# A change to a kernel

A Trainium2 kernel in raw Bass. Each change is traced through the code before it is run; then its result is given, and at the end why.

## The inputs

From the reference program:

~~~python
D_MODEL = 2048
BATCH = 1
SEQ = 256
DEPTH = 1
Q_BLOCK = 128
HEAD_WIDTH = 128
MLA_HEADS = (D_MODEL // 2) // HEAD_WIDTH
MLA_NOPE_DIM = 128
MLA_ROPE_DIM = 64
MLA_V_DIM = 128
MLA_QK_DIM = MLA_NOPE_DIM + MLA_ROPE_DIM
MLA_Q_RANK = 768
MLA_KV_RANK = 512
MLA_WIDTH = MLA_HEADS * MLA_V_DIM
FOX_HEADS = (D_MODEL // 2) // HEAD_WIDTH
FOX_HEAD_DIM = HEAD_WIDTH
FOX_WIDTH = FOX_HEADS * FOX_HEAD_DIM
D_MIX = MLA_WIDTH + FOX_WIDTH
ROPE_THETA = 10000.0
NORM_EPS = 1e-6
IN_SPLITS = (MLA_Q_RANK, MLA_KV_RANK, MLA_ROPE_DIM, MLA_WIDTH,
             FOX_WIDTH, FOX_WIDTH, FOX_WIDTH, FOX_HEADS, FOX_WIDTH)
D_IN = (MLA_Q_RANK + MLA_KV_RANK + MLA_ROPE_DIM + MLA_WIDTH
        + 4 * FOX_WIDTH + FOX_HEADS)
HEAD_DIM = 128
HEADS_PER_GROUP = 4
DILATED_GROUPS = ((128, 1), (512, 4), (2048, 16))
N_ATT_GROUPS = 3
N_ATT_HEADS = N_ATT_GROUPS * HEADS_PER_GROUP
ATT_WIDTH = N_ATT_HEADS * HEAD_DIM
ATT_OUT_WIDTH = HEADS_PER_GROUP * HEAD_DIM
ROPE_DIM = HEAD_DIM // 4
def setup_inputs(seed=0):
    out = dict(first_inputs(seed))
    for name, value in second_inputs(seed + 1).items():
        if name != "x":
            out[name + "_2"] = value
    return out
def setup_inputs(seed=0):
    import zlib
    import numpy as np
    out = dict(_drawn_inputs(seed))
    spreads = {}
    factors = {'g_q_latent': 8.0,
     'g_kv_latent': 5.775,
     'g_post': 3.767,
     'ffn1_norm_2': 3.575,
     'mix_norm_2': 2.919,
     'sg_ln_g_2': 6.772,
     'sg_ln_b_2': 30.933,
     'sg_b_2': 4.781,
     'ffn2_norm_2': 4.054,
     'b_forget': 57.032}
    for name, (base, spread) in spreads.items():
        noise = np.random.default_rng([zlib.crc32(name.encode()), seed]).standard_normal(out[name].shape)
        drawn = base * np.exp(spread * noise) if base else spread * noise
        out[name] = __import__('jax').numpy.asarray(drawn.astype(out[name].dtype))
    for name, factor in factors.items():
        out[name] = (out[name] * factor).astype(out[name].dtype)
    return out
~~~

## The kernel

This version passes the check below. Parts that the changes do not touch are left out, as marked.

~~~python
import itertools
import math
from contextlib import ExitStack
import concourse.bass as bass
from concourse import mybir
F32 = mybir.dt.float32
F32R = mybir.dt.float32r
I32 = mybir.dt.int32
ACT = mybir.ActivationFunctionType
ALU = mybir.AluOpType
AX = mybir.AxisListType
P = 128
D = 2048
SEQ = 256
HALVES = SEQ // P
W = 512
KD = D // P
CHUNKS = D // W
FF = 5632
KF = FF // P
FF_CHUNKS = FF // W
QUAD = 32
QUADS = P // QUAD
TURN = HALVES * W // QUADS
# ... lines 25 to 43 left out
SG_W = SG_GROUPS * P
# ... lines 45 to 49 left out
RING = 4
AHEAD = 3
G_D = KD // TILES
# ... lines 53 to 60 left out
FOURS = 2
FOUR_PARTS = ("four_left", "four_right", "outer", "inner")
def four(k):
    return [(part, k) for part in FOUR_PARTS]
CHUNK_ORDER = ([("left", k) for k in range(2, 7)] + four(0) + [("left", 7), ("right", 2)] + four(1)
               + [("right", k) for k in range(3, G_D)])
CHUNK_GROUPS = len(CHUNK_ORDER)
LAST_FOUR = max(o for o, (kind, _) in enumerate(CHUNK_ORDER) if kind == "inner")
# ... lines 69 to 79 stand in the diff
FFN_TURN = 2
FFN_TURNS = (FF_CHUNKS - 1) // FFN_TURN
# ... lines 82 to 93 left out
DOWN_ORDERS = [down_order(5, 7, 3), down_order(6, 4, 3)]
DOWN_LAST_FOUR = [max(o for o, (kind, _) in enumerate(order) if kind == "inner") for order in DOWN_ORDERS]
# ... lines 96 to 116 left out
CHUNK_LOADS = sum(kind not in SUM_KINDS for kind, _ in CHUNK_ORDER)
FFN_LOADS = sum(kind not in SUM_KINDS for kind, _ in FFN_ORDER)
LOADS_BEFORE = list(itertools.accumulate((kind not in SUM_KINDS for kind in KINDS), initial=0))
def kind_of(m):
    return KINDS[m] if m < ALL_GROUPS else None
# ... lines 122 to 125 left out
    while kind_of(m) in SUM_KINDS or load_index(m) != n:
# ... lines 127 to 133 left out
EX_MIX = EX_X1 + CHUNKS - 1
# ... lines 135 to 160 left out
    for _ in range(4):
# ... lines 162 to 170 left out
def outer_tiles(m):
    left, right = load_index(m) % RING, load_index(m + 1) % RING
    blocks = (TILES * left, TILES * right + 1)
    if blocks[0] < blocks[1]:
        return slice(blocks[0], blocks[1] + 1, blocks[1] - blocks[0]), 0
# ... lines 176 to 182 stand in the diff
        if self.turn is not None and self.adds.get(what):
            v = v + self.turn * (times * self.adds[what] // ring)
        return v
    def loop(self, engine, turns, adds):
        with engine.Fori(0, turns) as i:
            before = dict(self.n)
# ... lines 189 to 194 left out
        self.turn, self.adds = None, {}
def build(nc, x, positions, w_in, w_uq, w_ukv, b_forget, w_out, g_post, ffn1_w_gate_2, ffn1_w_up_2,
# ... lines 197 to 199 left out
    with ctx:
        LINE = 2048
        top = (nc.sbuf_base + LINE - 1) // LINE * LINE
        def place_at(name, shape, dt, offset):
            size = int(np_prod(shape[1:])) * 4
            assert offset + size <= nc.sbuf_usable_end, (name, offset + size, nc.sbuf_usable_end)
            return nc.alloc_sbuf_tensor_at(name, shape, dt, offset=offset), (offset + size + 31) // 32 * 32
        xres, top = place_at("xres", [P, HALVES, D], F32, top)
        act_hi, top = place_at("act_hi", [P, KD, SEQ], F32R, top)
        act_lo, top = place_at("act_lo", [P, KD, SEQ], F32R, top)
        raw, top = place_at("raw", [P, RING, TILES, W], F32, top)
        whi, top = place_at("whi", [P, RING, TILES, W], F32R, top)
        wlo, top = place_at("wlo", [P, RING, TILES, W], F32R, top)
        fix, top = place_at("fix", [P, 544], F32, top)
        ident, mla_mask, tri, inv_freq = fix[:, 0:128], fix[:, 128:384], fix[:, 384:512], fix[:, 512:544]
        gain_rows, top = place_at("gain_rows", [GAIN_ROWS, P], F32, top)
        gains, top = place_at("gains", [P, GAIN_ROWS], F32, top)
        stats, top = place_at("stats", [P, HALVES, 4, 6], F32, top)
        stats2, top = place_at("stats2", [P, HALVES, 4, 6], F32, top)
        moments, top = place_at("moments", [P, len(NORMS), HALVES, 2], F32, top)
        ms, top = place_at("ms", [P, len(NORMS), HALVES], F32, top)
        root, top = place_at("root", [P, len(NORMS), HALVES], F32, top)
        rs, top = place_at("rs", [P, len(NORMS), HALVES], F32, top)
        soft, top = place_at("soft", [P, 4, HALVES], F32, top)
        share, top = place_at("share", [P, 4, HALVES], F32, top)
        spare, top = place_at("spare", [P, HALVES], F32, top)
        ssq, top = place_at("ssq", [P, 3, HALVES], F32, top)
        region = top = (top + LINE - 1) // LINE * LINE
        lat, top = place_at("lat", [P, HALVES, LAT], F32, region)
        kv, top = place_at("kv", [P, HALVES, HEADS * 2 * P], F32, top)
        gpost = kv[:, 0, :]
        gate_tmp = kv[:, 1, 0:HALVES * W].rearrange("p (h n) -> p h n", h=HALVES)
        fox, top = place_at("fox", [P, HALVES, 3 * FOX], F32, top)
        o_sb, top = place_at("o_sb", [P, HALVES, D], F32, top)
        s1 = lat[:, 0, 0:384]
        pos_i, top = place_at("pos_i", [P, HALVES], I32, top)
        pos_f, top = place_at("pos_f", [P, HALVES], F32, top)
        angle, top = place_at("angle", [P, 4, HALVES, ROPE // 2], F32, top)
        krT_even = angle[:].rearrange("p a h d -> p (a h d)")
        forget, top = place_at("forget", [P, 8, HALVES, HEADS], F32, top)
        ncT, top = place_at("ncT", [HEADS, SEQ], F32, top)
        ones, top = place_at("ones", [P, P], F32, top)
        bfb, top = place_at("bfb", [P, HEADS], F32, top)
        q_at = (top + LINE - 1) // LINE * LINE
        q, top = place_at("q", [P, HALVES, HEADS * QK], F32, q_at)
        lat_hi, top = place_at("lat_hi", [P, 10, SEQ], F32R, top)
        lat_lo, top = place_at("lat_lo", [P, 10, SEQ], F32R, top)
        krT_odd_at = top
        o_hi, top = place_at("o_hi", [P, KD, SEQ], F32R, q_at)
        o_lo, top = place_at("o_lo", [P, KD, SEQ], F32R, top)
        nc_rows = [place_at(f"nc_rows{i}", [P, HEADS // 2, SEQ], F32, q_at + (12 + 16 * i) * SEQ * 4)[0] for i in range(2)]
        krT_odd, top = place_at("krT_odd", [P, SEQ], F32, max(top, krT_odd_at))
# ... lines 252 to 254 left out
        CHUNK = HALVES * W
        late = [place_at(f"late{i}", [P, CHUNK], F32, q_at + (12 + 4 * i) * 1024)[0] for i in range(5)]
# ... lines 257 to 264 left out
        fox_turned = o_sb[:, 0, FOX:FOX + CHUNK]
        fox_back = [o_sb[:, 1, FOX:FOX + CHUNK]] * 2 + [late[2][:], fox[:, 0, FOX:FOX + CHUNK]]
# ... lines 267 to 272 stand in the diff
        h_turned, _ = place_at("h_turned", [P, CHUNK], F32, h_turned)
        h_back, _ = place_at("h_back", [P, CHUNK], F32, h_back)
        four_hi, four_lo = (h[:, KF - 4 * FFN_FOURS // TILES:KF, :].rearrange("p k n -> p (k n)").rearrange(
            "p (q i n) -> p q i n", q=FFN_FOURS, i=4) for h in (h_hi, h_lo))
        early_tile = KF - 4 * FFN_FOURS // TILES - W // SEQ
        early_all, _ = place_at("early_all", [P, KF * SEQ // W + 1, W], F32, region + early_tile * SEQ * 4)
        early_sums = early_all[:, 0:KF * SEQ // W + 1:KF * SEQ // W, :]
        down_hi, down_lo = (a[:, KD - 2 * DOWN_FOURS:KD, :].rearrange("p k n -> p (k n)").rearrange(
            "p (q i n) -> p q i n", q=DOWN_FOURS, i=4) for a in (act_hi, act_lo))
        down_raw = h_sb[:].rearrange("p h n -> p (h n)").rearrange("p (q i n) -> p q i n", q=TILES, i=4)
# ... lines 283 to 289 stand in the diff
        merged_at = top
        merged_hi, top = place_at("merged_hi", [P, KD, SEQ], F32R, top)
        merged_lo, top = place_at("merged_lo", [P, KD, SEQ], F32R, top)
        qk2, top = place_at("qk2", [P, HALVES, 2 * ATT_W], F32, region)
        assert top == merged_at
        v2, top = place_at("v2", [P, HALVES, ATT_W], F32, top)
        u2, top = place_at("u2", [P, HALVES, SG_W], F32, top)
        vs2, top = place_at("vs2", [P, HALVES, SG_W], F32, top)
# ... lines 298 to 300 left out
        att_hi, top = place_at("att_hi", [P, PER_GROUP, SEQ], F32R, top)
        att_lo, top = place_at("att_lo", [P, PER_GROUP, SEQ], F32R, top)
        att_o, top = place_at("att_o", [P, HALVES, W], F32, top)
        s2_at = top
        s2, top = place_at("s2", [P, GROUPS_M, 384], F32, top)
        pt2_at = top
        pt2, top = place_at("pt2", [P, GROUPS_M, 384], F32, top)
        qkT2_at = top
        qkT2, top = place_at("qkT2", [P, 2 * SEQ], F32, top)
        wspT, top = place_at("wspT", [P, SG_GROUPS, P], F32, top)
        assert top == qkT2_at + 2 * CHUNK * 4
        merge_hi, _ = place_at("merge_hi", [P, FOURS, 4, P], F32R, qkT2_at)
        merge_lo, _ = place_at("merge_lo", [P, FOURS, 4, P], F32R, qkT2_at + CHUNK * 4)
        qkv_left, _ = place_at("qkv_left", [P, HALVES, W], F32, qkT2_at)
        qkv_right, _ = place_at("qkv_right", [P, HALVES, W], F32, qkT2_at + CHUNK * 4)
        qkv_hi, _ = place_at("qkv_hi", [P, FOURS, 4, P], F32R, s2_at - CHUNK * 4)
        qkv_lo, _ = place_at("qkv_lo", [P, FOURS, 4, P], F32R, pt2_at)
        mfix, top = place_at("mfix", [P, 832], F32, top)
        ln_gb, top = place_at("ln_gb", [P, 3 * HALVES * W], F32, top)
        ln_g, ln_b = ln_gb[:, 0:SG_W], ln_gb[:, SG_W:2 * SG_W]
# ... lines 321 to 327 left out
        mix_turned, _ = place_at("mix_turned", [P, CHUNK], F32, top_of_att + CHUNK * 4)
        turned_s, _ = place_at("turned_s", [P, CHUNK], F32, s2_at)
        back_s, _ = place_at("back_s", [P, CHUNK], F32, pt2_at)
# ... lines 331 to 336 left out
        first_rows, _ = place_at("first_rows", [P, CHUNK], F32, top_of_att)
        flat_vs = vs2[:].rearrange("p h n -> p (h n)")
        mix_back = ([flat_vs[:, i * CHUNK:(i + 1) * CHUNK] for i in range(3)]
# ... lines 340 to 343 left out
        acc = [ctx.enter_context(nc.psum_tensor(f"acc{i}", [P, HALVES, W], F32)) for i in range(2)]
        tr = [ctx.enter_context(nc.psum_tensor(f"tr{i}", [P, W], F32)) for i in range(2)]
        s_ps = ctx.enter_context(nc.psum_tensor("s_ps", [P, W], F32))
        o_ps = ctx.enter_context(nc.psum_tensor("o_ps", [P, W], F32))
        q1, q5, q6, q7 = s_ps, o_ps, tr[0], tr[1]
        def sem(name):
            return ctx.enter_context(nc.semaphore(name))
# ... lines 351 to 359 left out
        acc_free = [sem(f"acc_free{i}") for i in range(2)]
        chunk_ready = sem("chunk_ready")
        chunk_split = sem("chunk_split")
# ... lines 363 to 380 left out
        wsp_in, mfix_in, ln_in, gpost_in, gfinal_in = (sem("wsp_in"), sem("mfix_in"), sem("ln_in"),
# ... lines 382 to 385 left out
        vector_step = sem("vector_step")
        pool_step = sem("pool_step")
# ... lines 388 to 404 stand in the diff
        def _(sp):
            at = Place()
            def load(w, k, col, width=W, extra=None):
                n = load_index(at.n["group"])
# ... lines 409 to 416 stand in the diff
                cols = slice(col, col + main) if isinstance(col, int) else bass.ds(col, main)
                sp.dma_start(raw[:, slot, tiles, 0:main], rows[:, :, cols]).then_inc(raw_in[slot], 16)
# ... lines 419 to 474 left out
            def paired(w, left, right):
# ... lines 476 to 510 left out
        def _(pool):
            nc.gpsimd.memset(ones[:], 1.0).then_inc(ones_ready, 1)
            pool.wait_ge(group_used, G_D)
            pool.dma_start(bfb[:], b_forget[:, :].partition_broadcast(P)).then_inc(bias_in, 16)
            blocks = [d.rearrange("(a j) q r -> q j a r", a=QUADS) for d in turn_dram]
            def exchange(n, left, back, run=TURN):
                pool.wait_ge(turned, n + 1)
                pool.dma_start(turn_dram[n % 2][:, :, 0:run],
                               left.rearrange("p (q r) -> p q r", q=QUADS)).then_inc(turn_left, 16)
                pool.wait_ge(turn_left, 16 * (n + 1))
                if n:
                    pool.wait_ge(turn_landed, 16 * QUADS * n)
                if n == EX_FOX[1]:
                    pool.wait_ge(rows_copied, 4)
                if n == EX_PAIR[0]:
                    pool.wait_ge(rows_copied, 3)
                elif n in EX_PAIR:
                    pool.wait_ge(pair_copied, EX_PAIR.index(n))
                elif n in EX_LATE:
                    pool.wait_ge(pair_copied, PAIRS + EX_LATE.index(n))
# ... lines 531 to 556 stand in the diff
                exchange(EX_FOX[i], fox_turned, fox_back[i])
                exchange(EX_PAIR[i], pair_turned, pair_back, PAIR // QUADS)
            pool.wait_ge(forget_v, 5)
            pool.dma_start(nc_dram, ncT[:]).then_inc(nc_left, 16)
            pool.wait_ge(nc_left, 16)
            for part in range(2):
                pool.dma_start(nc_rows[part][:], nc_dram[part * (HEADS // 2):(part + 1) * (HEADS // 2), :]
                               .partition_broadcast(P)).then_inc(nc_landed, 16)
            for i in range(CHUNKS - 1):
                exchange(EX_LATE[i], late_turned, late_back, PAIR // QUADS)
                exchange(EX_O[i], o_turned, o_back)
            pool.wait_ge(values_done, 2 * HEADS)
            pool.dma_start(gpost[:], g_post[:, :].partition_broadcast(P)).then_inc(gpost_in, 16)
            ffn(FFN_AT[0], EX_FFN1, ffn1_w_gate_2, ffn1_w_up_2, 0)
# ... lines 571 to 586 stand in the diff
            for c in range(SG_W // W):
                cols = slice(c * W, (c + 1) * W)
                pool.wait_ge(ln_centred, c + 1)
                for half in range(HALVES):
# ... lines 591 to 594 left out
                    nc.gpsimd.tensor_tensor(vs2[:, half, cols], vs2[:, half, cols], ln_b[:, cols],
                                            ALU.add).then_inc(ln_done, 1)
# ... lines 597 to 607 left out
            pool.wait_ge(chunk_split, CHUNK_SPLITS)
            pool.dma_start(gfinal[:], final_norm_2[:, :].partition_broadcast(P)).then_inc(gfinal_in, 16)
        @block.tensor
        def _(pe):
            at = Place()
            at.n["post_hi"], chunks_split = POST_HI, [0]
            def groups(count, hi, lo, width=W, opening_from=None, between=None, ends_by_half=0):
                if at.n["unit"] >= 2:
                    pe.wait_ge(acc_free[at.n["unit"] % 2], at.target("unit", 0, 2, 2))
                if at.n["chunk"] and opening_from is None:
                    pe.wait_ge(chunk_split, at.target("chunk"))
                pair = acc[at.n["unit"] % 2]
# ... lines 620 to 652 left out
                for j in range(opens, count - ends_by_half):
# ... lines 654 to 659 left out
                    if opening_from == POST_OPENED and j % 2 == 0:
                        pe.wait_ge(chunk_split, chunks_split[0] + j // 2 + 1)
# ... lines 662 to 680 left out
            def paired(order, hi, lo, comb_hi, comb_lo, ends_by_half=0):
                left, right = acc[at.n["unit"] % 2], acc[(at.n["unit"] + 1) % 2]
                pe.wait_ge(acc_free[at.n["unit"] % 2], at.target("unit", 0, 2, 2))
                pe.wait_ge(chunk_split, at.target("chunk"))
# ... lines 685 to 694 left out
                def products(kind, k, m):
                    if kind == "left":
                        return plain(left, k)
                    if kind == "right":
                        return plain(right, k)
                    if kind == "four_left":
# ... lines 701 to 707 stand in the diff
                opened_banks, uses = [], {}
                for o, (kind, k) in enumerate(order):
                    for bank, _, _, _ in products(kind, k, first_group + o):
                        uses[str(bank)] = o
                right_first = min(o for o, (kind, _) in enumerate(order) if kind in ("right", "four_right"))
                for o, (kind, k) in enumerate(order[:len(order) - ends_by_half]):
                    slot = at.n["group"] % RING
                    terms = products(kind, k, at.n["group"])
                    if kind == "four_left" and k == 0:
                        pe.wait_ge(q_free, at.target("paired", 1))
                    if o == right_first:
                        pe.wait_ge(acc_free[(at.n["unit"] + 1) % 2], at.target("unit", 1, 2, 2))
# ... lines 720 to 797 left out
            def landed(n):
# ... lines 799 to 981 left out
            def ffn(first_one):
# ... lines 983 to 1004 left out
                for i in at.loop(pe, FFN_TURNS, dict(group=FFN_TURN * FFN_CHUNK, unit=2 * FFN_TURN, chunk=FFN_TURN,
                                                     paired=FFN_TURN)):
# ... lines 1007 to 1088 left out
        def _(act):
# ... lines 1090 to 1092 left out
            def split_hi(n):
# ... lines 1094 to 1097 left out
                slot = m % RING
                if kind_of(m) == "early":
# ... lines 1100 to 1109 stand in the diff
                    source = sums_at(m)[kind_of(m) == "inner"]
                else:
# ... lines 1112 to 1116 left out
                    source = raw[:, place % RING, :, :]
                if m >= RING:
                    act.wait_ge(group_used, at.target("group", n + 1 - RING))
                tiles = slice(1, 2) if kind_of(m) == "four_right" else slice(0, TILES)
# ... lines 1121 to 1129 left out
            def paired(order):
# ... lines 1131 to 1139 left out
            def pair():
                return acc[at.n["unit"] % 2], acc_free[at.n["unit"] % 2]
            def chunk_hi(hi, tile, gain=None, tiles=4):
                for b in range(tiles // 2):
                    bank = at.n["job"] % 2
                    act.wait_ge(tr_done, at.target("job", 1))
                    if gain is None:
                        first = tile + 2 * b
# ... lines 1148 to 1219 left out
            def copy_out(dest, cols, norm, width=W):
                unit_ready()
                a, free = pair()
                nc.scalar.activation(dest[:, 0, cols], a[:, 0, 0:width], ACT.Copy,
                                     scale=scaled(norm, 0)).then_inc(free, 1)
            def activate(dest, func, norm):
                unit_ready()
                a, free = pair()
# ... lines 1228 to 1343 left out
            for c in range(4):
                for j in groups(G_D):
# ... lines 1346 to 1351 left out
                    if j == 7:
# ... lines 1353 to 1355 left out
                        a, free = pair()
                        for half in range(HALVES):
                            nc.scalar.activation(gate_tmp[:, half, :], a[:, half, :], ACT.Silu,
                                                 scale=scaled("pre", half)).then_inc(free, 1)
# ... lines 1360 to 1382 left out
            def round_four(dest, source):
                rounded[0] += 1
                act.wait_ge(four_summed, rounded[0])
                nc.scalar.activation(dest, source, ACT.Copy).then_inc(four_rounded, 1)
            def ffn(norm, first_one):
# ... lines 1388 to 1401 left out
                for j in groups(G_D):
                    if j == 2:
                        round_four(four_hi[:, 0:TILES], four_raw)
                    if j == 4:
                        round_four(four_hi[:, TILES:FFN_FOURS], four_raw[:, 0:FFN_FOURS - TILES])
# ... lines 1407 to 1413 stand in the diff
                                turned_hi(h_hi, i * (4 * FFN_TURN) + 4 * turn, h_back[:])
                            if j == FFN_LAST_FOUR:
                                unit_ready()
                                nc.scalar.activation(g_sb[:, 0, :], q1[:], ACT.Copy).then_inc(q1_copied, 1)
                            if j == FFN_LAST_FOUR + 2:
                                act.wait_ge(acc_free[at.n["unit"] % 2], at.target("unit", 0, 2, 2) + 2)
# ... lines 1420 to 1424 left out
                for c in (0, 2):
                    for j in paired(DOWN_ORDERS[c // 2]):
                        if c == 0 and j in (1, 3, 5):
                            if j == 1:
                                act.wait_ge(group_used, DOWN_AT[0 if first_one else 1])
# ... lines 1430 to 1437 stand in the diff
                            unit_ready()
                            nc.scalar.activation(g_sb[:, 0, :], q1[:], ACT.Copy).then_inc(q1_copied, 1)
# ... lines 1440 to 1455 left out
            def q1_out(dest):
                unit_ready()
                nc.scalar.activation(dest[:, 0, :], q1[:], ACT.Copy).then_inc(q1_copied, 1)
# ... lines 1459 to 1537 left out
            for i in at.loop(act, CHUNKS - 1, dict(group=MERGE_GROUPS, unit=4, chunk=1, ready=1, turn=1, paired=1,
                                                   load=CHUNK_LOADS + 8, made=2 * FOURS, gates=2)):
# ... lines 1540 to 1578 left out
        def _(dve):
# ... lines 1580 to 1585 left out
            def split_lo(n):
                m = at.n["group"] + n
                if at.turn is None and m >= ALL_GROUPS:
# ... lines 1589 to 1603 stand in the diff
                target = raw_target(n)
                if at.turn is not None:
                    target = target + at.turn * (16 * at.adds.get("load", at.adds["group"]) // RING)
                dve.wait_ge(raw_in[n % RING], target)
            def outer_sums(m):
                raw_filled(m)
                raw_filled(m + 1)
                dve.wait_ge(lo_ready, at.target("group", m - 1 - at.n["group"]))
# ... lines 1612 to 1621 stand in the diff
                                        ALU.add).then_inc(sums_made, 1)
                at.n["made"] += 1
            def inner_sums(m):
                if at.turn is not None and "gated" in at.adds:
                    dve.wait_ge(turned, at.target("turn", 1))
                dve.wait_ge(sums_made, at.target("made"))
                outer, inner = sums_at(m)
                t1 = outer_tiles(m)[1] if kind_of(m + 2) == "outer" else 0
                sum_settled(nc.vector.tensor_tensor(inner[:, 0, :], outer[:, t1, :],
                                                    raw[:, load_index(m + 1) % RING, 1, :], ALU.add))
                nc.vector.tensor_tensor(inner[:, 1, :], inner[:, 0, :], raw[:, load_index(m) % RING, 1, :],
                                        ALU.add).then_inc(sums_made, 1)
                at.n["made"] += 1
# ... lines 1635 to 1638 left out
            def paired(order):
# ... lines 1640 to 1647 left out
            def combine(hi, lo, x, combined):
# ... lines 1649 to 1656 left out
                nc.vector.tensor_tensor(c3, a12, c6, ALU.add).then_inc(four_summed, 1)
                summed[0] += 1
            def combined_lo(dest_hi, dest_lo, combined):
                dve.wait_ge(four_rounded, summed[0])
                nc.vector.tensor_tensor(dest_lo, combined, dest_hi.bitcast(F32),
                                        ALU.subtract).then_inc(four_ready, 1)
                dve.wait_ge(four_ready, summed[0])
            def sum_settled(instruction):
                at.n["sums"] += 1
                instruction.then_inc(sum_step, 1)
                dve.wait_ge(sum_step, at.target("sums"))
            def fours_out(for_left, for_right):
                unit_ready()
                dve.wait_ge(q1_copied, at.target("paired", 1))
                sum_settled(nc.vector.tensor_tensor(for_right[:, 1, :], q6[:], for_left[:, 0, :], ALU.add))
                sum_settled(nc.vector.tensor_tensor(for_left[:, 1, :], q7[:], for_right[:, 1, :], ALU.add))
# ... lines 1673 to 1682 stand in the diff
                nc.vector.tensor_tensor(parts, acc[(at.n["unit"] + side) % 2][:], parts, ALU.add).then_inc(free, 2)
                dve.wait_ge(free, at.target("unit", side, 2, 2) + 2)
                dve.sem_inc(pair_summed, 1)
# ... lines 1686 to 1694 left out
            def pair():
                return acc[at.n["unit"] % 2], acc_free[at.n["unit"] % 2]
            def chunk_lo(hi, lo, tile, gain=None, tiles=4):
                for b in range(tiles // 2):
                    bank = at.n["job"] % 2
                    dve.wait_ge(tr_hi, at.target("chunk_job", 1))
                    if gain is None:
                        first = tile + 2 * b
# ... lines 1703 to 1716 left out
                dve.sem_inc(chunk_split, 1)
# ... lines 1718 to 1820 left out
            def copy_out(dest, cols, norm, width=W):
                unit_ready()
                a, free = pair()
# ... lines 1824 to 1894 left out
            def add_residual(c, factor):
                unit_ready()
                a, free = pair()
# ... lines 1898 to 1909 left out
                    nc.vector.scalar_tensor_tensor(xres[:, half, own], acc[at.n["unit"] % 2][:, half, cols], factor,
                                                   xres[:, half, own], ALU.mult, ALU.add).then_inc(last_added, 1)
# ... lines 1912 to 2138 left out
            def post_gain(c, half):
                a, free = acc[(20 + c) % 2], acc_free[(20 + c) % 2]
# ... lines 2141 to 2183 left out
            dve.sem_inc(chunk_ready, 1)
# ... lines 2185 to 2194 left out
            def ffn(norm, first_one):
# ... lines 2196 to 2202 left out
                for j in groups(G_D):
# ... lines 2204 to 2208 left out
                    if first_one and j in (5, 6):
                        if j == 5:
                            dve.wait_ge(chunk_ready, at.n["ready"])
# ... lines 2212 to 2217 left out
                def gated():
                    norm_ready(norm)
                    unit_ready()
                    dve.wait_ge(acc_free[(at.n["unit"] - 1) % 2], at.target("unit", -1, 2, 2) + 2)
                    a, free = pair()
                    for half in range(HALVES):
                        last = nc.vector.scalar_tensor_tensor(h_sb[:, half, :], a[:, half, :], scaled(norm, half),
                                                              g_sb[:, half, :], ALU.mult, ALU.mult)
                        last.then_inc(free, 1)
                    dve.wait_ge(free, at.target("unit", 0, 2, 2) + 2)
                    nc.vector.transpose(h_turned[:].rearrange("p (q m i) -> p m q i", q=QUADS, i=QUAD),
                                        h_sb[:].rearrange("p h (k q j) -> p (h k) q j", q=QUADS, j=QUAD)
                                        ).then_inc(turned, 1)
# ... lines 2231 to 2239 stand in the diff
                    for half in range(HALVES):
                        last = nc.vector.scalar_tensor_tensor(h_sb[:, half, :], h_sb[:, half, :], scaled(norm, half),
                                                              g_sb[:, half, :], ALU.mult, ALU.mult)
                    sum_settled(last)
# ... lines 2244 to 2246 left out
                for j in groups(G_D):
                    if j == 1:
                        dve.wait_ge(chunk_split, at.n["chunk"])
                        combine(act_hi[:, 0:2 * TILES, :], act_lo[:, 0:2 * TILES, :], four_x, four_raw)
                        combined_lo(four_hi[:, 0:TILES], four_lo[:, 0:TILES], four_raw)
                        if first_one:
                            dve.sem_inc(q_free, 1)
                    if j == 3:
# ... lines 2255 to 2257 left out
                        combined_lo(four_hi[:, TILES:FFN_FOURS], four_lo[:, TILES:FFN_FOURS],
                                    four_raw[:, 0:FFN_FOURS - TILES])
                    if j == 7:
                        gated()
# ... lines 2262 to 2275 stand in the diff
                                paired_gated()
                next_gain = GAINS["mix"]
                def residual_out(c):
# ... lines 2279 to 2281 left out
                    if not first_one:
                        if c == 0:
                            dve.wait_ge(gfinal_in, 16)
                        dve.wait_ge(chunk_ready, at.n["ready"] + c + 1)
# ... lines 2286 to 2295 left out
                for c in (0, 2):
                    for j in paired(DOWN_ORDERS[c // 2]):
# ... lines 2298 to 2300 left out
                            combine(h_hi[:, 2 * j:2 * j + 4, :], h_lo[:, 2 * j:2 * j + 4, :], down_x, down_raw)
                        if c == 0 and j in (1, 3, 5):
# ... lines 2303 to 2310 stand in the diff
                                turn_out(1)
                        if j == DOWN_LAST_FOUR[c // 2]:
                            fours_out(g_sb, h_sb)
# ... lines 2314 to 2330 left out
            def heads_out(c):
# ... lines 2332 to 2345 left out
                dve.wait_ge(turn_left, 16 * (EX_MIX + c))
                turn_heads(mix_turned[:], rows)
            for j in groups(G_D):
# ... lines 2349 to 2356 left out
                if j == 7:
                    norm_ready("mix")
                    dve.wait_ge(mfix_in, 16)
                    heads_out(0)
                if j == 4:
                    dve.wait_ge(chunk_split, at.n["chunk"] - 3)
                    combine(act_hi[:, 0:2 * FOURS, :], act_lo[:, 0:2 * FOURS, :], qkv_x, qkv_raw)
                if j == 5:
                    combined_lo(qkv_hi[:], qkv_lo[:], qkv_raw)
            for i in range(QKV_PAIRS):
# ... lines 2367 to 2373 stand in the diff
                        pair_out(0, qkv_left[:])
                    if i < 3 and j == LEFT_DONE + 3:
# ... lines 2376 to 2380 left out
            for c in range(6):
                for j in groups(G_D):
# ... lines 2383 to 2390 left out
                    for where, step, h, g in MIX_STEPS:
# ... lines 2392 to 2409 left out
                        elif step == "values":
# ... lines 2411 to 2414 left out
                            if h == PER_GROUP - 1:
                                dve.wait_ge(values_used, at.n["value"])
                                dve.sem_inc(chunk_ready, 1)
                                dve.wait_ge(scores_used, at.n["score"])
# ... lines 2419 to 2457 left out
            def merge_chunk(first_one, i=None, last=False):
# ... lines 2459 to 2476 left out
                for j in groups(2):
                    if j == 1:
# ... lines 2479 to 2483 left out
                        a, free = pair()
# ... lines 2485 to 2489 left out
                for j in groups(6):
# ... lines 2491 to 2495 left out
                    if j == 5:
# ... lines 2497 to 2502 left out
                        a, free = pair()
# ... lines 2504 to 2514 left out
            for i in at.loop(dve, CHUNKS - 2, dict(group=MERGE_GROUPS, unit=4, chunk=1, chunk_job=2, ready=1, turn=1,
                                                   paired=1, sums=FOURS + 4, load=CHUNK_LOADS + 8, made=2 * FOURS,
                                                   gates=2)):
# ... lines 2518 to 2557 left out
def _constants():
# ... lines 2559 to 2568 left out
    for i, d in enumerate(DILATIONS):
        before = (s >= t) if d == 1 else ((t - s) % d == 0)
# ... lines 2571 to 2594 left out
        args.append(nc.dram_tensor(name, a.shape, mybir.dt.from_np(a.dtype), kind="ExternalInput").ap())
# ... lines 2596 to 2599 left out
~~~

## The check

Each version is built for the chip and then run in the instruction-level simulator with its race detector on. The run must end, and the outputs must be finite and agree with the reference within bounds. A version can fail by a data race, a semaphore race, a deadlock, NaN or inf, wrong values, a read of memory that it has not written, or a refusal by the build. The simulator fills memory that was never written with NaN and refuses most reads of bytes that still belong to an earlier tile. The race detector takes semaphore waits and drains, with what follows from them, as order. Queue order serves between TensorE's matmuls and transposes, except in the row-tile case below; on another engine it does not order a compute instruction's write after an earlier compute instruction's read, whatever the distance. It also counts as data races, when nothing orders them, two engines on one PSUM bank and 32-partition quadrant, reads included; two matmuls from different row tiles of one tiling mode into one bank and quadrant; and two Pool instructions in which different Q7 cores both read or both write the same 16 partitions, the cores being counted from each operand's start partition. A wait on an engine's compute instruction covers its earlier compute instructions. Most reads of SBUF or PSUM bytes last written under another tensor's name are refused, padding included.

## Change 1, to the kernel above

~~~diff
--- before.py
+++ after.py
@@ -69,11 +69,11 @@
 TURNED_AT = len(CHUNK_ORDER) - 4
 LEFT_DONE = max(o for o, (kind, _) in enumerate(CHUNK_ORDER) if kind in ("left", "inner"))
 FFN_FOURS = 3
-SUM_KINDS = ("outer", "early", "late", "inner")
+SUM_KINDS = ("outer", "early", "inner")
 def landed_four(k, outer):
     return [(outer if part == "outer" else part, k) for part in FOUR_PARTS]
 FFN_ORDER = ([("left", k) for k in range(3, 7)] + landed_four(0, "early") + [("left", 7)] + four(1) + [("right", 3)]
-             + landed_four(2, "late") + [("right", k) for k in range(4, G_D)])
+             + four(2) + [("right", k) for k in range(4, G_D)])
 FFN_CHUNK = len(FFN_ORDER)
 FFN_LAST_FOUR = max(o for o, (kind, _) in enumerate(FFN_ORDER) if kind == "inner")
 FFN_TURNED_AT = FFN_CHUNK - 3
@@ -176,7 +176,7 @@
     return slice(blocks[1], blocks[0] + 1, blocks[0] - blocks[1]), 1
 class Place:
     def __init__(self):
-        self.n = dict(group=0, unit=0, job=0, chunk=0, ready=0, score=0, value=0, turn=0, paired=0, sums=0, load=0, made=0, gated=0, gates=0, early=0, late=0)
+        self.n = dict(group=0, unit=0, job=0, chunk=0, ready=0, score=0, value=0, turn=0, paired=0, sums=0, load=0, made=0, gated=0, gates=0, early=0)
         self.turn, self.adds = None, {}
     def target(self, what, more=0, times=1, ring=1):
         v = times * ((self.n[what] + more) // ring)
@@ -267,6 +267,7 @@
         fox_rows = [fox[:, 1, 0:CHUNK], fox[:, 0, 0:CHUNK]]
         h_hi, top = place_at("h_hi", [P, KF, SEQ], F32R, region)
         h_lo, top = place_at("h_lo", [P, KF, SEQ], F32R, top)
+        gate_at = top
         g_sb, top = place_at("g_sb", [P, HALVES, W], F32, top)
         h_sb, top = place_at("h_sb", [P, HALVES, W], F32, top)
         h_turned, h_back = top, top + QUADS * TURN * 4
@@ -283,7 +284,7 @@
         down_x = g_sb[:].rearrange("p h n -> p (h n)").rearrange("p (k n) -> p k n", n=SEQ)
         gfinal, top = place_at("gfinal", [P, D], F32, top)
         four_raw = h_turned[:].rearrange("p (q i n) -> p q i n", q=FOURS, i=4)
-        late_sums = h_turned[:].rearrange("p (t n) -> p t n", n=W)
+        gate_and_up, _ = place_at("gate_and_up", [P, 2 * HALVES, W], F32, gate_at)
         four_x = h_sb[:].rearrange("p h n -> p (h n)").rearrange("p (k n) -> p k n", n=SEQ)
         sg_hi, top = place_at("sg_hi", [P, SG_GROUPS, SEQ], F32R, region)
         sg_lo, top = place_at("sg_lo", [P, SG_GROUPS, SEQ], F32R, top)
@@ -388,17 +389,15 @@
         out_a, out_v, out_sent = sem("out_a"), sem("out_v"), sem("out_sent")
         four_summed, four_rounded, four_ready = sem("four_summed"), sem("four_rounded"), sem("four_ready")
         q1_copied, q_free, gate_ready, sum_step = sem("q1_copied"), sem("q_free"), sem("gate_ready"), sem("sum_step")
-        early_in, late_in = sem("early_in"), sem("late_in")
+        early_in = sem("early_in")
         sums_made, pair_scaled, pair_summed = sem("sums_made"), sem("pair_scaled"), sem("pair_summed")
         def sums_at(m):
             if QKV_AT <= m < QKV_AT + QKV_PAIRS * CHUNK_GROUPS:
                 return qkv_left[:], qkv_right[:]
             if MERGE_AT <= m < MERGE_AT + (CHUNKS - 1) * MERGE_GROUPS:
                 return sig_a, sig_g
-            outer = m if kind_of(m) in ("outer", "early", "late") else m - 1
-            if kind_of(m) == "four_left":
-                outer = m + 2
-            return {"early": early_sums, "late": late_sums}.get(kind_of(outer), g_sb[:]), h_sb[:]
+            outer = {"four_left": m + 2, "inner": m - 1}.get(kind_of(m), m)
+            return early_sums if kind_of(outer) == "early" else g_sb[:], h_sb[:]
         block = ctx.enter_context(nc.Block())
         after_ffn1 = FFN_AT[0] + FFN_GROUPS
         @block.sync
@@ -409,8 +408,10 @@
                 slot = n % RING
                 if n >= RING:
                     before = place_of_load(n - RING, at.n["group"])
+                    if kind_of(before) == "four_left":
+                        before += 1
                     sp.wait_ge(lo_ready, at.target("group", before + 1 - at.n["group"]))
-                half_place = kind_of(at.n["group"]) == "four_right" and kind_of(at.n["group"] + 1) in ("early", "late")
+                half_place = kind_of(at.n["group"]) == "four_right" and kind_of(at.n["group"] + 1) == "early"
                 tiles = slice(1, 2) if half_place else slice(0, TILES)
                 rows = w[k * TILES * P:(k + 1) * TILES * P, :].rearrange("(t p) n -> p t n", p=P)[:, tiles, :]
                 main = width - (HEADS if extra is not None else 0)
@@ -531,26 +532,23 @@
                 for quad in range(QUADS):
                     pool.dma_start(back[quad * QUAD:(quad + 1) * QUAD].rearrange("p (a r) -> p a r", a=QUADS),
                                    blocks[n % 2][quad][:, :, 0:run]).then_inc(turn_landed, 16)
-            def landed_sums(dest, landed, w_gate, w_up, k, chunk, use):
+            def landed_sums(w_gate, w_up, k, chunk, use):
                 cols = slice(chunk * W, (chunk + 1) * W)
                 even, odd = slice(2 * k * P, (2 * k + 1) * P), slice((2 * k + 1) * P, (2 * k + 2) * P)
-                pool.dma_start(dest[:, 0, :], w_gate[even, cols]).then_inc(landed, 16)
-                pool.dma_start(dest[:, 1, :], w_up[even, cols]).then_inc(landed, 16)
-                pool.wait_ge(landed, 64 * use + 32)
-                pool.dma_start(dest[:, 0, :], w_up[even, cols], accum_op=ALU.add).then_inc(landed, 16)
-                pool.dma_start(dest[:, 1, :], w_up[odd, cols], accum_op=ALU.add).then_inc(landed, 16)
+                pool.dma_start(early_sums[:, 0, :], w_gate[even, cols]).then_inc(early_in, 16)
+                pool.dma_start(early_sums[:, 1, :], w_up[even, cols]).then_inc(early_in, 16)
+                pool.wait_ge(early_in, 64 * use + 32)
+                pool.dma_start(early_sums[:, 0, :], w_up[even, cols], accum_op=ALU.add).then_inc(early_in, 16)
+                pool.dma_start(early_sums[:, 1, :], w_up[odd, cols], accum_op=ALU.add).then_inc(early_in, 16)
             def ffn(at_group, exchange_at, w_gate, w_up, use):
-                first, third = (next(k for kind, k in FFN_ORDER if kind == outer) for outer in ("early", "late"))
-                early_at = next(o for o, (kind, _) in enumerate(FFN_ORDER) if kind == "early")
+                early_at, first = next((o, k) for o, (kind, k) in enumerate(FFN_ORDER) if kind == "early")
                 pool.wait_ge(group_used, at_group + G_D)
-                landed_sums(early_sums, early_in, w_gate, w_up, first, 1, use)
+                landed_sums(w_gate, w_up, first, 1, use)
                 for i in range(FF_CHUNKS):
                     exchange(exchange_at + i, h_turned[:], h_back[:])
-                    if i + 1 < FF_CHUNKS:
-                        landed_sums(late_sums, late_in, w_gate, w_up, third, i + 1, use + i)
                     if i + 2 < FF_CHUNKS:
                         pool.wait_ge(lo_ready, at_group + 2 * G_D + i * FFN_CHUNK + early_at + 1)
-                        landed_sums(early_sums, early_in, w_gate, w_up, first, i + 2, use + i + 1)
+                        landed_sums(w_gate, w_up, first, i + 2, use + i + 1)
             for i in range(5):
                 exchange(EX_MLA + i, mla_turned[i], mla_back[i])
             for i in range(4):
@@ -571,16 +569,18 @@
             for c in range(CHUNKS - 1):
                 exchange(EX_X1 + c, h_turned[:], h_back[:])
             pool.wait_ge(group_used, after_ffn1)
+            pool.dma_start(mfix[:], mix_fixed).then_inc(mfix_in, 16)
+            pool.wait_ge(chunk_split, 4 + 3 + 4 + 4 + FF_CHUNKS + 3)
             squares = sg_w_2.rearrange("g (a i) (b j) -> b i (g a) j", i=QUAD, j=QUAD)
+            for i in range(6):
+                exchange(EX_MIX + i, mix_turned[:], mix_back[i])
+                if i == 1:
+                    pool.dma_start(ln_g, sg_ln_g_2[:, :].partition_broadcast(P)).then_inc(ln_in, 16)
+                if i == 3:
+                    pool.dma_start(ln_b, sg_ln_b_2[:, :].partition_broadcast(P)).then_inc(ln_in, 16)
             for b in range(QUADS):
                 pool.dma_start(wsp_raw[b * QUAD:(b + 1) * QUAD, :].rearrange("p (m j) -> p m j", j=QUAD),
                                squares[b]).then_inc(wsp_in, 16)
-            pool.dma_start(mfix[:], mix_fixed).then_inc(mfix_in, 16)
-            pool.wait_ge(chunk_split, 4 + 3 + 4 + 4 + FF_CHUNKS + 3)
-            pool.dma_start(ln_g, sg_ln_g_2[:, :].partition_broadcast(P)).then_inc(ln_in, 16)
-            pool.dma_start(ln_b, sg_ln_b_2[:, :].partition_broadcast(P)).then_inc(ln_in, 16)
-            for i in range(6):
-                exchange(EX_MIX + i, mix_turned[:], mix_back[i])
             pool.wait_ge(ln_in, 32)
             n = 0
             exchange(EX_HEADS, mix_turned[:], head_back)
@@ -701,7 +701,7 @@
                         return [block(q1[:], 0, 2 * k, 0), block(left[:, 0, :], 0, 2 * k + 1, 1)]
                     if kind == "four_right":
                         return [combined(right[:, 0, :], k, 0, 1)]
-                    if kind in ("outer", "early", "late"):
+                    if kind in ("outer", "early"):
                         t1 = outer_tiles(m - 2)[1] if kind == "outer" else 0
                         return [combined(q5[:], k, 1, t1), combined(q7[:], k, 3, 1 - t1)]
                     return [combined(q6[:], k, 2, 0), block(left[:, 1, :], 1, 2 * k + 1, 1)]
@@ -1100,10 +1100,6 @@
                     at.n["early"] += 1
                     act.wait_ge(early_in, at.target("early", 0, 64))
                     source = early_sums
-                elif kind_of(m) == "late":
-                    at.n["late"] += 1
-                    act.wait_ge(late_in, at.target("late", 0, 64))
-                    source = late_sums
                 elif kind_of(m) in ("outer", "inner"):
                     at.n["made"] += 1
                     act.wait_ge(sums_made, at.target("made"))
@@ -1407,7 +1403,7 @@
                 at.n["turn"] = EX_FFN1 if first_one else EX_FFN2
                 for i in at.loop(act, FFN_TURNS, dict(group=FFN_TURN * FFN_CHUNK, unit=2 * FFN_TURN, chunk=FFN_TURN,
                                                       turn=FFN_TURN, paired=FFN_TURN, load=FFN_TURN * FFN_LOADS,
-                                                      made=FFN_TURN * (FFN_FOURS + 1), early=FFN_TURN, late=FFN_TURN)):
+                                                      made=FFN_TURN * (2 * FFN_FOURS - 1), early=FFN_TURN)):
                     for turn in range(FFN_TURN):
                         for j in paired(FFN_ORDER):
                             if j == FFN_TURNED_AT:
@@ -1430,8 +1426,8 @@
                             round_four(down_hi[:, j - 1:j + 1], down_raw)
                         if c == 0 and j == 8:
                             turned_hi(h_hi, KF - 4, h_back[:])
-                        if first_one and c and j in (4, DOWN_LAST_FOUR[1] + 2):
-                            done = 0 if j == 4 else 1
+                        if first_one and c and j in (3, DOWN_LAST_FOUR[1] + 2):
+                            done = 0 if j == 3 else 1
                             turned_hi(act_hi, 4 * done, h_back[:], next_gain + 4 * done)
                             at.n["ready"] += 1
                         if j == DOWN_LAST_FOUR[c // 2]:
@@ -1589,15 +1585,13 @@
                     return
                 width = LAT2 if LAT2_FIRST <= m < LAT2_END else W
                 slot = m % RING
-                sums_next = kind_of(m + 1) == "four_left"
-                if sums_next:
-                    outer_sums(m + 1)
                 tiles = slice(1, 2) if kind_of(m) == "four_right" else slice(0, TILES)
                 dve.wait_ge(hi_ready, at.target("group", n + 1))
                 nc.vector.tensor_tensor(wlo[:, slot, tiles, 0:width], split_source(m)[:, tiles, 0:width],
                                         whi[:, slot, tiles, 0:width].bitcast(F32), ALU.subtract).then_inc(lo_ready, 1)
-                if sums_next:
-                    inner_sums(m + 1)
+                if kind_of(m) == "four_left":
+                    outer_sums(m)
+                    inner_sums(m)
             raw_blocks = raw[:].rearrange("p s t n -> p (s t) n")
             def raw_filled(m):
                 n = load_index(m)
@@ -1612,10 +1606,6 @@
                 if kind_of(m + 2) == "early":
                     at.n["early"] += 1
                     dve.wait_ge(early_in, at.target("early", 0, 64))
-                    return
-                if kind_of(m + 2) == "late":
-                    at.n["late"] += 1
-                    dve.wait_ge(late_in, at.target("late", 0, 64))
                     return
                 nc.vector.tensor_tensor(sums_at(m)[0], raw_blocks[:, outer_tiles(m)[0], :],
                                         raw[:, load_index(m + 1) % RING, 0, :].unsqueeze(1).to_broadcast([P, TILES, W]),
@@ -1673,10 +1663,17 @@
                 sum_settled(nc.vector.tensor_tensor(for_right[:, 0, :], q5[:], for_right[:, 1, :], ALU.subtract))
                 sum_settled(nc.vector.tensor_tensor(for_right[:, 1, :], q5[:], for_left[:, 1, :], ALU.subtract))
                 dve.sem_inc(q_free, 1)
-            def left_out(for_left):
+            def chunk_fours_out():
                 unit_ready()
-                nc.vector.tensor_tensor(for_left, acc[at.n["unit"] % 2][:], for_left,
-                                        ALU.add).then_inc(acc_free[at.n["unit"] % 2], 2)
+                left, free = pair()
+                dve.wait_ge(q1_copied, at.target("paired", 1))
+                sum_settled(nc.vector.tensor_tensor(h_sb[:, 0, :], q6[:], g_sb[:, 0, :], ALU.add))
+                sum_settled(nc.vector.tensor_tensor(h_sb[:, 1, :], q7[:], h_sb[:, 0, :], ALU.add))
+                nc.vector.tensor_tensor(g_sb[:], left[:], gate_and_up[:, 0:4:3, :], ALU.add).then_inc(free, 2)
+                dve.wait_ge(free, at.target("unit", 0, 2, 2) + 2)
+                sum_settled(nc.vector.tensor_tensor(h_sb[:], q5[:].unsqueeze(1).to_broadcast([P, HALVES, W]), h_sb[:],
+                                                    ALU.subtract))
+                dve.sem_inc(q_free, 1)
             def pair_out(side, parts):
                 unit_ready()
                 free = acc_free[(at.n["unit"] + side) % 2]
@@ -2231,9 +2228,7 @@
                 def paired_gated():
                     unit_ready()
                     right = (at.n["unit"] + 1) % 2
-                    for half in range(HALVES):
-                        nc.vector.tensor_tensor(h_sb[:, half, :], acc[right][:, half, :], h_sb[:, half, :],
-                                                ALU.add).then_inc(acc_free[right], 1)
+                    nc.vector.tensor_tensor(h_sb[:], acc[right][:], h_sb[:], ALU.add).then_inc(acc_free[right], 2)
                     dve.wait_ge(acc_free[right], at.target("unit", 1, 2, 2) + 2)
                     dve.wait_ge(gate_ready, at.target("gated", 1))
                     at.n["gated"] += 1
@@ -2262,14 +2257,13 @@
                 at.n["turn"] = EX_FFN1 if first_one else EX_FFN2
                 for i in at.loop(dve, FFN_TURNS, dict(group=FFN_TURN * FFN_CHUNK, unit=2 * FFN_TURN, chunk=FFN_TURN,
                                                       chunk_job=2 * FFN_TURN, turn=FFN_TURN, paired=FFN_TURN,
-                                                      sums=FFN_TURN * (FFN_FOURS + 4 + 1), load=FFN_TURN * FFN_LOADS,
-                                                      gated=FFN_TURN, made=FFN_TURN * (FFN_FOURS + 1),
-                                                      early=FFN_TURN, late=FFN_TURN)):
+                                                      sums=FFN_TURN * (FFN_FOURS + 3 + 1), load=FFN_TURN * FFN_LOADS,
+                                                      gated=FFN_TURN, made=FFN_TURN * (2 * FFN_FOURS - 1),
+                                                      early=FFN_TURN)):
                     for turn in range(FFN_TURN):
                         for j in paired(FFN_ORDER):
                             if j == FFN_LAST_FOUR:
-                                fours_out(g_sb, h_sb)
-                                left_out(g_sb[:])
+                                chunk_fours_out()
                             if j == FFN_TURNED_AT:
                                 turned_lo(h_hi, h_lo, i * (4 * FFN_TURN) + 4 * turn, h_back[:])
                             if j == FFN_CHUNK - 1:
@@ -2303,8 +2297,8 @@
                             combined_lo(down_hi[:, j - 1:j + 1], down_lo[:, j - 1:j + 1], down_raw)
                         if c == 0 and j == 8:
                             turned_lo(h_hi, h_lo, KF - 4, h_back[:])
-                        if first_one and c and j in (4, DOWN_LAST_FOUR[1] + 2):
-                            done = 0 if j == 4 else 1
+                        if first_one and c and j in (3, DOWN_LAST_FOUR[1] + 2):
+                            done = 0 if j == 3 else 1
                             turned_lo(act_hi, act_lo, 4 * done, h_back[:], next_gain + 4 * done)
                             at.n["ready"] += 1
                             if not done:
@@ -2367,7 +2361,7 @@
                 for j in paired(CHUNK_ORDER):
                     if i and j == 0:
                         dve.wait_ge(pair_scaled, 2 * i)
-                    if 0 < i < 3 and j == 3:
+                    if 0 < i < 3 and j == 0:
                         heads_out(2 * i)
                     if j == LAST_FOUR:
                         fours_out(qkv_left, qkv_right)
~~~

### Trace

**Step 1. Inventory, in diff order.**
- Orders: `"late"` leaves `SUM_KINDS`, and `landed_four(2, "late")` becomes `four(2)`. `Place` loses its `late` count.
- Layout: `gate_at` records the start of `g_sb`. `late_sums` goes, and `gate_and_up` `[P, 4, W]` is placed at `gate_at`.
- Semaphores and `sums_at`: `late_in` goes, and the outer sums of the third four go to `g_sb`.
- Loader: a raw slot that held `four_left` waits one place longer on `lo_ready`. Half-width loads remain only before `early`.
- Pool: `landed_sums` serves only `early_sums`. The `wsp_raw`, `ln_g` and `ln_b` loads move among the mix exchanges.
- PE and ACT: the late branches go. The `made` stride changes. A turn-back in the down phase moves from j = 4 to j = 3.
- DVE `split_lo`: sums are formed after the lo part of `four_left`, not before the lo part of the preceding place.
- DVE output: `left_out` and the use of `fours_out` in the FFN chunk loop become `chunk_fours_out`. `paired_gated` uses one two-half add. Loop strides change.
- DVE later: the same j = 3 move, and `heads_out(2 * i)` moves to j = 0.

**Step 2. FFN order and counts.** The order is left 3–6 at places 0–3, the first four at 4–7, left 7 at 8, the second four at 9–12, right 3 at 13, the third four at 14–17, and right 4–7 at 18–21. So `FFN_CHUNK` is 22, `FFN_LAST_FOUR` is 17 and `FFN_TURNED_AT` is 19. Sums made by DVE per chunk are inner 0, outer 1, inner 1, outer 2, inner 2, which is five. `2 * FFN_FOURS - 1` is five. ACT increments `made` for two outers and three inners, also five. With `FFN_TURN` = 2 the stride of 10 agrees on both engines.

**Step 3. `sums` stride.** `inner_sums` calls `sum_settled` once, three times per chunk. `chunk_fours_out` calls it for h row 0, for h row 1 and for the final subtraction, three times. `paired_gated` calls it once. The total is seven, which equals `FFN_FOURS + 3 + 1`. No stale target arises here.

**Step 4. Can a raw slot be refilled under the sums?** For `four_left` at m, DVE issues lo(m), `outer_sums(m)`, `inner_sums(m)` and then lo(m+1). The sums read both loads' slots. A load replacing m's slot takes `before += 1`, so it waits until lo(m+1) has incremented. A load replacing the slot of m+1 waits for the same instruction. The check states that a wait on an engine's compute instruction covers its earlier compute instructions, so the sum reads are covered.

Could this cycle? DVE needs the load of m+1 before it forms the sums. That load reuses the slot of the load four earlier, whose place lies before m. If that earlier place is itself a `four_left`, its partner also lies before m. No cycle appears.

**Step 5. Sum destinations.** For place 14, `sums_at(14)` maps to 16 with kind outer, which gives `g_sb[:]` and `h_sb[:]`. For place 17, kind inner maps to 16 and gives the same pair. The second four used the same buffers at 11 and 12. `outer_sums(14)` waits for `lo_ready` through 13, which follows lo(12). Each lo waits on `hi_ready`, so ACT's reads are finished too. The reuse is ordered. At place 4 the outer lands in `early_sums`, `early` increments once per chunk on each engine, and Pool adds 64 per use.

**Step 6. Arithmetic of `chunk_fours_out`.** ACT writes q1 to `g_sb[:, 0, :]`, and DVE waits on `q1_copied`. Then h0 = q6 + q1, h1 = q7 + h0, g0 = left0 + q1, g1 = left1 + h1, and finally h0 = q5 − h0 and h1 = q5 − h1. The old form gave right0 = q5 − (q6 + q1), right1 = q5 − (q7 + q6 + q1) and gate row 1 = left1 + q7 + q6 + q1. The values agree.

Is the combined add legal? It takes one PSUM tensor, `left[:]`, and one SBUF view. The PSUM page allows at most one tensor input from PSUM, and this has one. Slice `0:4:3` selects rows 0 and 3, so the shape is `[P, 2, W]`, equal to `left[:]`. Row 3 lies at 3·2048 = 6144 bytes past `gate_at`. `g_sb` takes 2·512·4 = 4096 bytes, a multiple of 32, so row 3 is `h_sb[:, 1, :]`. The address is right.

**Step 7. Order around that add.** Its h1 input is settled by the wait inside `sum_settled`. The next instruction overwrites `h_sb`, but first comes `dve.wait_ge(free, at.target("unit", 0, 2, 2) + 2)`, which the add itself satisfies. The overwrite is ordered after the read.

**Step 8. Who wrote those bytes, and under which name?** The add reads `gate_and_up[:, 0:4:3, :]`. `gate_and_up` is its own tensor, allocated by `place_at("gate_and_up", [P, 2 * HALVES, W], F32, gate_at)`; it is not a view of `g_sb` or `h_sb`.

On the first FFN chunk, the last writer of row 0 is `nc.scalar.activation(g_sb[:, 0, :], q1[:], ACT.Copy)`. The last writer of row 3 is `sum_settled(nc.vector.tensor_tensor(h_sb[:, 1, :], q7[:], h_sb[:, 0, :], ALU.add))`. Both write under other names. No printed line writes under `gate_and_up`.

The check refuses most reads of bytes last written under another tensor's name. Comparable pieces avoid this: `early_sums` is a slice of `early_all` and is written and read through it. `four_x` and `down_x` are views made by `rearrange` of `h_sb` and `g_sb`, so they keep their tensor. The new operand lacks that property, and the first call at place 17 meets it.

**Step 9. Wider add in `paired_gated`.** The add increments `acc_free[right]` by 2 where two increments of 1 stood, and the wait is on +2, so the total is unchanged. It has one PSUM input.

**Step 10. Pool and later moves.** `wsp_raw` now loads after six mix exchanges. Each exchange waits on `turned`, and the lines that consume `wsp_in` are left out, as is the placement of `wsp_raw`. Whether a cycle exists cannot be settled from the print. `heads_out(2 * i)` at j = 0 still follows the wait on `pair_scaled`, though its body is mostly left out. The turn-back at j = 3 of the second down pair moves identically on ACT and DVE. All these places run after the first FFN's chunk loop has begun, so they come later than step 8.

**Step 11. Weighing.** Counts, slots, arithmetic and operand shapes hold. Step 8 does not depend on timing: the first chunk of the first FFN reads, through `gate_and_up`, bytes owned by `g_sb` and `h_sb`. The open questions of step 10 are only possible and come later. The forecast is that the simulator refuses that read as belonging to another tensor.

Verdict before the run: it reads memory that it has not written, or goes out of bounds (chance of passing: 6 in 100).

### Result

The version read memory that it had not written, or went out of bounds.

~~~text
RuntimeError: Attempt to read data for sbuf tensor gate_and_up_100 (id: 57) accessed memory that's potentially conflicting with
  - g_sb_94 (line 206, 
~~~

## Trying a fix

Step 8 found this fault. `gate_and_up_100 (id: 57)` is its strided operand and `g_sb_94` the first named owner; the message is cut after `line 206,`. One allocation must own all four rows, with `g_sb` and `h_sb` as its views; this keeps the single add.

~~~diff
--- before.py
+++ after.py
@@ -268,7 +268,6 @@
         h_hi, top = place_at("h_hi", [P, KF, SEQ], F32R, region)
         h_lo, top = place_at("h_lo", [P, KF, SEQ], F32R, top)
-        gate_at = top
-        g_sb, top = place_at("g_sb", [P, HALVES, W], F32, top)
-        h_sb, top = place_at("h_sb", [P, HALVES, W], F32, top)
+        gate_and_up, top = place_at("gate_and_up", [P, 2 * HALVES, W], F32, top)
+        g_sb, h_sb = gate_and_up[:, 0:HALVES, :], gate_and_up[:, HALVES:2 * HALVES, :]
         h_turned, h_back = top, top + QUADS * TURN * 4
         h_turned, _ = place_at("h_turned", [P, CHUNK], F32, h_turned)
@@ -285,5 +284,4 @@
         gfinal, top = place_at("gfinal", [P, D], F32, top)
         four_raw = h_turned[:].rearrange("p (q i n) -> p q i n", q=FOURS, i=4)
-        gate_and_up, _ = place_at("gate_and_up", [P, 2 * HALVES, W], F32, gate_at)
         four_x = h_sb[:].rearrange("p h n -> p (h n)").rearrange("p (k n) -> p k n", n=SEQ)
         sg_hi, top = place_at("sg_hi", [P, SG_GROUPS, SEQ], F32R, region)
~~~

Writes through `g_sb` and `h_sb` now belong to `gate_and_up`, so the strided add reads its own tensor. The two former sizes of 4096 bytes make 8192, so `h_turned` keeps its address. Printed uses only index or rearrange, as with the existing view `gpost`. Left-out uses could need a tensor handle, and the moved `wsp_raw` loads and the earlier `heads_out` may hide a second fault. A pass is likelier than not. Chance of passing: 77 in 100.

The patched version passed the check.

The run confirms that no second fault remains in the simulator (the patched version was not run on a chip). The patch only quiets the check: offsets, instructions and waits stay as they were, so the program does the same as before, and the wide add is kept. It gives up only the separate names `g_sb` and `h_sb`. That left-out uses accept slices was a guess, which the build has borne out.

## Why change 1 failed

The rule comes from the check's text: most reads of bytes last written under another tensor's name are refused, whatever the order. The kernel before the change used `g_sb` and `h_sb` in these sums under the names that wrote them. On a chip (not run) the old read would fetch the intended values: `dve.wait_ge(q1_copied, ...)` orders row 0 and the wait inside `sum_settled` orders row 3. Only the checker objects.

The trace in hindsight. The forecast was right, and by the real cause, found in step 8. Steps 8 and 11 are false where they place the read in the first FFN chunk: that chunk runs through `groups(G_D)` and `gated()`, and `chunk_fours_out` is called only in the loop of `FFN_TURNS` turns, which covers the other `FF_CHUNKS - 1` chunks, so the read first occurs in the second chunk. Step 5 is false where it says `outer_sums(14)` waits "through 13": the target is m − 1 = 13 increments, counted from place 0, which cover places 0 to 12. The reuse is still ordered, since lo(12) is included. Step 1 is inexact on the old `split_lo`: only the outer sums came before the lo part of the preceding place, while the inner sums came after it. It is also inexact where it moves the `wsp_raw` loads among the mix exchanges: they come after all six, as step 10 has it. Step 10 rested on left-out lines for `wsp_in` and `heads_out`. The patched version keeps those moves, so its pass settles for the simulator that they neither deadlock nor race.

To carry over. When a change reads through a tensor placed over other buffers, check that the last writer of all bytes read, padding included, used the same tensor or a view of it, because this checker tracks bytes by tensor name.
